# A change to a kernel

A Trainium2 kernel in raw Bass. Each change is traced through the code before it is run; then its result is given, and at the end why.

## The inputs

From the reference program:

~~~python
D_MODEL = 1024
BATCH = 1
SEQ = 512
DEPTH = 2
CHUNK = 64
N_MIXERS = 3
DEEPNORM_ALPHA = (2 * DEPTH) ** 0.25
DEEPNORM_BETA = (8 * DEPTH) ** -0.25
LN_EPS = 1e-5
RMS_EPS = 1e-6
NEG_INF = -1e30
GLA_HEADS = 4
GLA_DK = D_MODEL // 2 // GLA_HEADS
GLA_DV = D_MODEL // GLA_HEADS
GLA_GATE_RANK = 16
GLA_TAU = 16.0
GLA_HK = GLA_HEADS * GLA_DK
GLA_HV = GLA_HEADS * GLA_DV
RPA_HEADS = 16
RPA_HEAD_DIM = D_MODEL // RPA_HEADS
RPA_LEFT_CHUNKS = 8
RPA_BAND = (RPA_LEFT_CHUNKS + 1) * CHUNK
RPA_MAX_REL = 128
MLA_HEADS = 8
MLA_NOPE = 128
MLA_ROPE = 64
MLA_V = 128
MLA_Q_RANK = 384
MLA_KV_RANK = 256
MLA_QK = MLA_NOPE + MLA_ROPE
ROPE_BASE = 10000.0
Q_BLOCK = 128
FFN_HIDDEN = -(-8 * D_MODEL // (3 * 256)) * 256
N_GLA = len(range(0, DEPTH, N_MIXERS))
N_RPA = len(range(1, DEPTH, N_MIXERS))
N_MLA = len(range(2, DEPTH, N_MIXERS))
kernel_name = "hybrid_gla_chunkrel_mla_deepnorm"
_drawn_inputs = setup_inputs
def setup_inputs(seed: int = 0) -> dict:
    key = jax.random.key(seed)
    ks = jax.random.split(key, 20)
    D = D_MODEL
    gla_cols = 2 * GLA_HK + 2 * GLA_HV + GLA_GATE_RANK
    mla_cols = MLA_Q_RANK + MLA_KV_RANK + MLA_ROPE
    return {
        "x": jax.random.normal(ks[0], (BATCH, SEQ, D), jnp.float32),
        "gla_w_in": _w(ks[1], (N_GLA, D, gla_cols), D),
        "gla_w_gate_up": _w(ks[2], (N_GLA, GLA_GATE_RANK, GLA_HK), GLA_GATE_RANK),
        "gla_b_gate": 0.1 * jax.random.normal(ks[3], (N_GLA, GLA_HK), jnp.float32),
        "gla_norm_g": 1.0 + 0.02 * jax.random.normal(ks[4], (N_GLA, GLA_HV), jnp.float32),
        "gla_w_out": _w(ks[5], (N_GLA, GLA_HV, D), GLA_HV, DEEPNORM_BETA),
        "rpa_w_in": _w(ks[6], (N_RPA, D, 3 * D), D),
        "rpa_rel_bias": 0.5 * jax.random.normal(ks[7], (N_RPA, RPA_HEADS, 2 * RPA_MAX_REL + 1), jnp.float32),
        "rpa_w_out": _w(ks[8], (N_RPA, D, D), D, DEEPNORM_BETA),
        "mla_w_in": _w(ks[9], (N_MLA, D, mla_cols), D),
        "mla_q_norm_g": 1.0 + 0.02 * jax.random.normal(ks[10], (N_MLA, MLA_Q_RANK), jnp.float32),
        "mla_kv_norm_g": 1.0 + 0.02 * jax.random.normal(ks[11], (N_MLA, MLA_KV_RANK), jnp.float32),
        "mla_w_uq": _w(ks[12], (N_MLA, MLA_Q_RANK, MLA_HEADS * MLA_QK), MLA_Q_RANK),
        "mla_w_ukv": _w(ks[13], (N_MLA, MLA_KV_RANK, MLA_HEADS * (MLA_NOPE + MLA_V)), MLA_KV_RANK),
        "mla_w_out": _w(ks[14], (N_MLA, MLA_HEADS * MLA_V, D), MLA_HEADS * MLA_V, DEEPNORM_BETA),
        "ffn_w_in": _w(ks[15], (DEPTH, D, 2 * FFN_HIDDEN), D),
        "ffn_w_out": _w(ks[16], (DEPTH, FFN_HIDDEN, D), FFN_HIDDEN, DEEPNORM_BETA),
        "ln_g": 1.0 + 0.02 * jax.random.normal(ks[17], (DEPTH, 2, D), jnp.float32),
        "ln_b": 0.02 * jax.random.normal(ks[18], (DEPTH, 2, D), jnp.float32),
    }
def setup_inputs(seed=0):
    import zlib
    import numpy as np
    out = dict(_drawn_inputs(seed))
    spreads = {}
    factors = {'gla_b_gate': 6.384, 'gla_norm_g': 8.0, 'rpa_rel_bias': 2.886}
    for name, (base, spread) in spreads.items():
        noise = np.random.default_rng([zlib.crc32(name.encode()), seed]).standard_normal(out[name].shape)
        drawn = base * np.exp(spread * noise) if base else spread * noise
        out[name] = __import__('jax').numpy.asarray(drawn.astype(out[name].dtype))
    for name, factor in factors.items():
        out[name] = (out[name] * factor).astype(out[name].dtype)
    return out
~~~

## The kernel

This version passes the check below. Parts that the changes do not touch are left out, as marked.

~~~python
from contextlib import ExitStack
import numpy as np
import concourse.bass as bass
from concourse import mybir
F32 = mybir.dt.float32
F32R = mybir.dt.float32r
I32 = mybir.dt.int32
ALU = mybir.AluOpType
ACT = mybir.ActivationFunctionType
AX = mybir.AxisListType
P = 128
D_MODEL = 1024
SEQ = 512
# ... lines 14 to 20 left out
KD = D_MODEL // P
TILES = SEQ // P
HALF = 512
CHUNKS = SEQ // CHUNK
GLA_HEADS = 4
GLA_DK = D_MODEL // 2 // GLA_HEADS
GLA_DV = D_MODEL // GLA_HEADS
GLA_RANK = 16
LOW = 32
GLA_TAU = 16.0
GLA_HK = GLA_HEADS * GLA_DK
GLA_HV = GLA_HEADS * GLA_DV
# ... lines 33 to 39 left out
SLAB = 1024
RING = 4
# ... lines 42 to 56 stand in the diff
RPA_KQ = RPA_V + KD
# ... lines 58 to 71 left out
def place_of(n):
    for b in (FFN_IN[0], FFN_IN[1]):
        if b <= n < b + TAIL:
            return n - TAIL
        if b - TAIL <= n < b:
            return n + TAIL
    return n
# ... lines 79 to 91 left out
def raw_tables():
    slots, full, before, held, count = [], [], [], {}, [0] * (RAWS + MORE_RAWS)
    for pair in range(SLABS // 2):
        slot = pair % RAWS
        for f in range(DEPTH):
            q = pair - FFN_OUT[f] // 2
            if 0 <= q < DOWN // 2:
                slot = q % (RAWS + MORE_RAWS)
# ... lines 100 to 107 left out
def build_program(nc, a):
    ctx = ExitStack()
    with ctx:
        place = [(nc.sbuf_base + 31) // 32 * 32]
        def sb_at(name, shape, dt, offset):
            return nc.alloc_sbuf_tensor_at("s_" + name, shape, dt, offset=offset)
# ... lines 114 to 120 left out
        def sem(name):
            return ctx.enter_context(nc.semaphore(name))
        raw = sb("raw", [P, RAWS, 2, SLAB])
        w_hi = sb("w_hi", [P, RING, SLAB], F32R)
        s1_sum = sb_at("s1_sum", [P, RING, SLAB], F32, place[0])
        w_lo = sb("w_lo", [P, RING, SLAB], F32R)
        t_hi_at = place[0]
# ... lines 128 to 133 stand in the diff
        region = place[0]
        act_a = sb("act_a", [P, KF, SEQ])
        place[0] += 4 * KF * SEQ
        region_end = place[0]
        gate_at = place[0]
# ... lines 139 to 177 left out
        KB = 1024
# ... lines 179 to 188 left out
        def w_parts(n, cols):
            if n in w_early:
                return w_early[n][0][:, cols], w_early[n][1][:, cols]
            return w_hi[:, n % RING, cols], w_lo[:, n % RING, cols]
        SLOTS, FULL, HELD = raw_tables()
        more_raw = sb_at("more_raw", [P, MORE_RAWS, 2, SLAB], F32, t_lo_at)
        def raw_pair(slot):
            return raw[:, slot, :, :] if slot < RAWS else more_raw[:, slot - RAWS, :, :]
# ... lines 197 to 211 left out
        def halves_at(name, shape, hi, lo):
            return {"hi": sb_at(name + "_hi", shape, F32R, hi), "lo": sb_at(name + "_lo", shape, F32R, lo),
                    "sum": sb_at(name + "_sum", shape, F32, lo)}
# ... lines 215 to 221 left out
        EARLY_TOKS, LATE_TOKS = slice(0, SEQ // 2), slice(SEQ // 2, SEQ)
        get, at = carve(region, region_end)
        g_v = get("g_v", [P, TILES, D_MODEL])
        g_q = get("g_q", [P, GLA_HEADS, SEQ])
        g_ki = get("g_ki", [P, GLA_HEADS, SEQ])
        g_ke = get("g_ke", [P, GLA_HEADS, SEQ])
        rg_at = at[0]
        g_rg = get("g_rg", [P, TILES, D_MODEL])
# ... lines 230 to 234 left out
        g_am = get("g_am", [P, 2, GLA_HEADS * P])
# ... lines 236 to 241 stand in the diff
        g_e = get("g_e", [P, GLA_HEADS, SEQ])
        g_c = get("g_c", [P, GLA_HEADS, SEQ])
        get, _ = carve(kt_at, region_end)
        w_up = get("w_up", [GLA_RANK, GLA_HK])
        g_part = get("g_part", [P, SEQ])
        low_rows = get("low_rows", [P, SEQ], F32R)
        up_rows = get("up_rows", [P, GLA_HK], F32R)
        norm_g = sb_at("norm_g", [P, D_MODEL], F32, gate_at)
# ... lines 250 to 265 left out
        bank = [ctx.enter_context(nc.psum_tensor(f"bank{i}", [P, HALF], F32)) for i in range(8)]
        raw_full = [sem(f"raw_full{i}") for i in range(RAWS + MORE_RAWS)]
# ... lines 268 to 271 left out
        lo_done = sem("lo_done")
        slab_done = sem("slab_done")
# ... lines 274 to 277 left out
        h_full = sem("h_full")
# ... lines 279 to 308 left out
        copied = [sem(f"copied{n}") for n in range(2)]
# ... lines 310 to 337 stand in the diff
        ke_out = sem("ke_out")
# ... lines 339 to 381 left out
        GLA_Y_BANKS = [(4, 5), (2, 3), (4, 5), (0, 1)]
# ... lines 383 to 389 stand in the diff
        X_BLOCKS = [(slice(2, 3), slice(3, 4)), (slice(4, 6),), (slice(6, 8),)]
        SUM_BANKS = [{"a": (0, 1), "e": 4, "f": 5, "g": 3}, {"a": (6, 7), "e": 4, "f": 5, "g": 3}]
        DOWN_BANKS = [{"x": (6, 7), "y": (4, 5), "z": (0, 1), "w": (2, 3)}, {"x": (0, 1), "y": (4, 5), "z": (6, 7), "w": (2, 3)}]
        INTO = ("x", "z", "y", "x", "y", "x", "w")
        TAIL_FROM = JF - (2 * TAIL - 1)
        SOURCES = (("down", 0), ("down", 2), ("sums", 0), ("sums", 1), ("down", 3), ("sums", 2), ("sums", 3))
        SUM_STEPS = ((0, "down", 0), (0, "down", 1), (1, "sums", 0), (1, "down", 3),
                     (2, "down", 1), (2, "down", 3), (3, "sums", 1), (3, "down", 2))
        SUM_READY = {2: 2, 3: 4, 5: 6, 6: 8}
# ... lines 399 to 401 left out
        def blocks_of(n0, j):
            slot = (n0 + 2 * j) % RING
# ... lines 404 to 409 left out
        def parts_of(j):
            first, second = slice(0, SEQ // 2), slice(SEQ // 2, SEQ)
# ... lines 412 to 446 left out
        def _(sp):
            def load_pair(pair, slot):
                sp.dma_start(raw[:, slot, :, :], a["stream"][pair]).then_inc(raw_full[slot], 16)
            for i, (of_slab, j, cols) in enumerate(FIRST):
                if of_slab:
                    sp.dma_start(raw[:, 0, 0, cols], a["stream"][0][:, 0, cols]).then_inc(first_full[i], 16)
            sp.dma_start(raw[:, 0, 1, :], a["stream"][0][:, 1, :]).then_inc(raw_full[0], 16)
            sp.wait_ge(first_full[3], 16)
            load_pair(1, 1)
            sp.dma_start(wg_raw[:, :, :], a["w_gate_down"]).then_inc(small_full, 16)
            sp.dma_start(w_up[:, :], a["w_gate_up"]).then_inc(small_full, 16)
            sp.dma_start(b_gate[:, :], a["b_gate"]).then_inc(small_full, 16)
            for pair in range(RAWS, SLABS // 2):
                slot, n = SLOTS[pair], place_of(2 * pair)
                f = down_layer(n)
# ... lines 462 to 467 stand in the diff
                for p, j, blocks, at in down_runs(2 * (n - FFN_OUT[f])):
                    if slot >= RAWS:
                        sp.wait_ge(slab_done, FFN_OUT[f])
                    if p in SUM_READY:
                        sp.wait_ge(summed[f], 16 * SUM_READY[p])
                    array, which = SOURCES[p]
                    sp.dma_start(raw_pair(slot).rearrange("p a c -> p (a c)")[:, at * HALF:(at + blocks) * HALF],
                                 a[array][f, which, :, j * HALF:(j + blocks) * HALF]).then_inc(raw_full[slot], 16)
            for t in range(TILES - 1):
                sp.wait_ge(normed[3], t + 1)
                sp.dma_start(a["out"][t * P:(t + 1) * P, :], h[:, t, :]).then_inc(out_full, 16)
            for half in range(2):
                sp.wait_ge(normed[3], TILES + half)
                cols = slice(half * HALF, (half + 1) * HALF)
                sp.dma_start(a["out"][(TILES - 1) * P:, cols], h[:, TILES - 1, cols]).then_inc(out_full, 16)
            sp.wait_ge(out_full, 16 * (TILES + 1))
        @block.scalar
        def _(act):
            def split_hi(n):
                if n >= SLABS:
                    return
                pair = place_of(n) // 2
                act.wait_ge(raw_full[SLOTS[pair]], FULL[pair])
                before = n - 2 * RING if early_of(n - RING) is not None else n - RING
                if early_of(n) is not None:
                    if n < RPA_V:
                        act.wait_ge(inter_done, TILES - 1)
                    elif n < RPA_KQ:
                        act.wait_ge(op_lo[0], lo_parts_until(PRODUCTS - 1, 1))
                    else:
                        if early_of(n) == 0:
                            act.wait_ge(s_done, UNITS - PAIR_UNITS)
                        elif early_of(n) == 1:
                            act.wait_ge(s_done, UNITS)
                        elif early_of(n) == 2:
                            act.wait_ge(s_biased, UNITS)
                        else:
                            act.wait_ge(o_lo, RPA_PAIRS // 2)
                elif n >= RING:
                    act.wait_ge(slab_done, before + 1)
                cols, new = split_of(n)
                nc.scalar.activation(w_parts(n, cols)[0], raw_pair(SLOTS[pair])[:, n % 2, cols], ACT.Copy).then_inc(hi_done, new)
# ... lines 510 to 516 left out
            def load_gb(n):
                if n > 0:
                    act.wait_ge(normed[n - 1], TILES)
                act.dma_start(ln_gb[:, :, :], a["ln_gb"][n].partition_broadcast(P)).then_inc(gb_full, 16)
            def token_major(which, n0, bank_of, copy_out):
                for half in range(2):
                    for k in range(KD // 2):
                        n = n0 + half * (KD // 2) + k
                        split_hi(n + RING)
                    for t in range(TILES):
                        if t < TILES - 1:
                            act.wait_ge(tok_done[which], half * (TILES - 1) + t + 1)
                        else:
                            act.wait_ge(slab_done, n0 + (half + 1) * (KD // 2))
                        copy_out(half, t, bank[bank_of(half, t)]).then_inc(tok_out[which], 1)
# ... lines 532 to 709 left out
            for i in range(3):
                act.dma_start(x_t[:, 2 * i + 2:2 * i + 4, :], a["x_t"][:, 2 * i + 2:2 * i + 4, :]).then_inc(x_full[i], 16)
            for i, (of_slab, j, cols) in enumerate(FIRST):
                if of_slab:
                    act.wait_ge(first_full[i], 16)
                    nc.scalar.activation(w_hi[:, 0, cols], raw[:, 0, 0, cols], ACT.Copy).then_inc(first_hi, 1)
            act.wait_ge(first_hi, len(FIRST) // 2)
            for i in range(3):
# ... lines 718 to 720 left out
                for chunks in X_BLOCKS[i]:
                    nc.scalar.activation(t_hi[:, chunks, :], x_t[:, chunks, :], ACT.Copy).then_inc(x_hi, 1)
                if i > 0:
# ... lines 724 to 743 stand in the diff
            act.wait_ge(abs_done, GLA_HEADS)
# ... lines 745 to 773 stand in the diff
                    act.wait_ge(upd_done, t - 1)
                nc.scalar.activation(g_kt[:, t % 2, :], bank[5][:, :], ACT.Copy).then_inc(ke_out, 1)
# ... lines 776 to 967 left out
        def _(pool):
# ... lines 969 to 973 left out
            def split_lo(n):
                place = place_of(n)
                cols, new = split_of(n)
                hi, lo = w_parts(n, cols)
                pool.wait_ge(hi_done, place + 1)
                nc.gpsimd.tensor_tensor(lo, raw_pair(SLOTS[place // 2])[:, n % 2, cols], hi.bitcast(F32), ALU.subtract).then_inc(lo_done, new)
# ... lines 980 to 994 left out
            def block_sum(f, step):
                to, array, which = SUM_STEPS[step]
# ... lines 997 to 1002 left out
            def feed_forward(f, n0):
                def form_a22_low(i, j):
                    _, up_at, slot = blocks_of(n0, j)
# ... lines 1006 to 1025 left out
            nc.gpsimd.affine_select(out=causal[:, :, :], in_=causal[:, :, :], compare_op=ALU.is_ge, fill=0.0, base=0,
                                    pattern=[[0, GLA_HEADS], [1, P]], channel_multiplier=-1).then_inc(consts, 1)
# ... lines 1028 to 1050 stand in the diff
                nc.gpsimd.tensor_tensor(rstd_o[:, t, :], var_eps_o[:, t, :], minus_half[:, :], ALU.pow).then_inc(o_rstd, 1)
            for n in range(FFN_IN[0], FFN_IN[0] + TAIL):
                split_lo(n)
            out_projection(GLA_OUT, 0)
# ... lines 1055 to 1057 left out
            pool.wait_ge(lo_done, RPA_V + 1)
# ... lines 1059 to 1094 left out
        def _(dve):
# ... lines 1096 to 1100 left out
            def split_low(n):
                place = place_of(n)
                cols, new = split_of(n)
                hi, lo = w_parts(n, cols)
                dve.wait_ge(hi_done, place + 1)
                dve.wait_ge(lo_done, place)
                nc.vector.tensor_tensor(lo, raw_pair(SLOTS[place // 2])[:, n % 2, cols], hi.bitcast(F32), ALU.subtract).then_inc(lo_done, new)
# ... lines 1108 to 1355 left out
                    nc.vector.tensor_tensor(w_s32[j]["sum"][:, 0, :], raw[:, slot, 0, 0:HALF], raw[:, slot, 1, 0:HALF],
                                            ALU.subtract).then_inc(w_summed[f], 1)
# ... lines 1358 to 1362 left out
                    nc.vector.tensor_tensor(w_s32[j]["sum"][:, 1, :], s1_sum[:, up_at, 0:HALF], raw[:, slot, 0, 0:HALF],
                                            ALU.subtract).then_inc(w_summed[f], 1)
                    dve.wait_ge(w_summed[f], i * 8 + (4 * j + 3))
                    nc.vector.tensor_tensor(w_s4[j]["sum"][:, :], raw[:, slot, 0, HALF:], w_s32[j]["sum"][:, 1, :],
                                            ALU.subtract).then_inc(w_summed[f], 1)
# ... lines 1368 to 1375 left out
                    nc.vector.tensor_tensor(w_s32[j]["lo"][:, :, :], w_s32[j]["sum"][:, :, :], w_s32[j]["hi"][:, :, :].bitcast(F32),
                                            ALU.subtract).then_inc(form_lo[f], 1)
# ... lines 1378 to 1384 left out
                    nc.vector.tensor_tensor(w_s4[j]["lo"][:, :], w_s4[j]["sum"][:, :], w_s4[j]["hi"][:, :].bitcast(F32),
                                            ALU.subtract).then_inc(form_lo[f], 1)
# ... lines 1387 to 1439 left out
                    nc.vector.tensor_tensor(x_sums[name]["lo"][:, :, :], x_sums[name]["sum"][:, :, :],
                                            x_sums[name]["hi"][:, :, :].bitcast(F32), ALU.subtract).then_inc(x_sum_lo[f], 1)
# ... lines 1442 to 1479 left out
            def slab_low(n):
                dve.wait_ge(hi_done, n + 1)
                nc.vector.tensor_tensor(w_lo[:, n, :], raw[:, n // 2, n % 2, :], w_hi[:, n, :].bitcast(F32),
                                        ALU.subtract).then_inc(lo_done, 2 if n == 1 else 1)
            for i in range(3):
                if i == 0:
                    slab_low(1)
                for j, chunks in enumerate(X_BLOCKS[i]):
                    dve.wait_ge(x_hi, (i + 1 if i else j) + 1)
                    nc.vector.tensor_tensor(t_lo[:, chunks, :], x_t[:, chunks, :], t_hi[:, chunks, :].bitcast(F32),
                                            ALU.subtract).then_inc(x_lo, 1)
                if i > 0:
                    slab_low(i + 1)
# ... lines 1493 to 1514 stand in the diff
                    dve.wait_ge(x_lo, 4)
                    dve.wait_ge(first_by_dve, 6)
                nc.vector.tensor_scalar(g_c[:, hd, :], bank[hd][:, :], b_gate[:, hd:hd + 1], 0.0, ALU.add, ALU.min).then_inc(min_done, 1)
            dve.wait_ge(min_done, GLA_HEADS)
# ... lines 1519 to 1521 left out
            for hd in range(GLA_HEADS):
                nc.vector.tensor_tensor_scan(g_c[:, hd, :], keep[:, :], g_c[:, hd, :], 0.0, ALU.mult, ALU.add).then_inc(cum_done, 1)
            dve.wait_ge(cum_done, GLA_HEADS)
# ... lines 1525 to 1554 stand in the diff
                    dve.wait_ge(intra_done, t - 1)
# ... lines 1556 to 1746 left out
        def _(pe):
            def three(out, l_hi, l_lo, r_hi, r_lo, start, stop, skip=False):
                nc.tensor.matmul(out, l_hi, r_hi, start=start, stop=False, skip_group_check=skip)
                nc.tensor.matmul(out, l_hi, r_lo, start=False, stop=False, skip_group_check=skip)
                return nc.tensor.matmul(out, l_lo, r_hi, start=False, stop=stop, skip_group_check=skip)
# ... lines 1752 to 1867 left out
            def feed_forward(f, n0, ln):
# ... lines 1869 to 1891 left out
                def x_block(half, toks):
                    ks = slice(half * KD // 2, (half + 1) * KD // 2)
# ... lines 1894 to 1896 left out
                def pair(i, j, first):
# ... lines 1898 to 1925 left out
                    product(out_g, a22, x_block(0, LATE_TOKS), True).then_inc(multiplied[f], 1)
                    pe.wait_ge(form_lo[f], i * 8 + (4 * j + 4))
                    pe.wait_ge(copied[f], i * 6 + (3 * j + 3))
                    product(out_a, s4, x_block(1, LATE_TOKS), False).then_inc(slab_done, 2)
# ... lines 1930 to 1935 left out
            for _ in range(WARM):
# ... lines 1937 to 1971 stand in the diff
                    if hd == GLA_HEADS - 1:
                        last.then_inc(ke_turned, 1)
            def gla_scores(t, heads=range(GLA_HEADS)):
                toks = slice(t * P, (t + 1) * P)
                for hd in heads:
                    last = nc.tensor.matmul(bank[4][:, hd * P:(hd + 1) * P], g_ki[:, hd, toks], g_q[:, hd, toks],
                                            start=True, stop=True)
                    if hd == GLA_HEADS - 1:
                        last.then_inc(sc_done, 1)
# ... lines 1981 to 1998 left out
            def turn_y(t):
                pe.wait_ge(y_done, t + 1)
# ... lines 2001 to 2012 stand in the diff
                    if t >= 1:
# ... lines 2014 to 2018 left out
                    gla_scores(t + 1)
                else:
# ... lines 2021 to 2026 stand in the diff
                if t >= 1:
# ... lines 2028 to 2163 left out
            PIECES = {0: (0, 6), 2: (0, 3), 3: (0, 7)}
            FIRST_PIECES = {0: (0, 5), 2: (1, 4), 3: (0, 6)}
# ... lines 2166 to 2183 left out
            for r, (p, tiles) in enumerate(ROUNDS):
                for t in tiles:
                    scores(p, t)
                beside, behind = (FIRST_PIECES if p == 0 else PIECES)[tiles[0]]
# ... lines 2188 to 2234 left out
def _rows(w):
    return w.reshape(-1, P, SLAB)
def _token_major(w):
    return w.reshape(KD // 2, 2, P, 2, HALF).transpose(3, 0, 2, 1, 4).reshape(KD, P, SLAB)
def _paired(x, y):
    return np.stack([x, y], axis=1).reshape(-1, P, SLAB)
def kernel(x, gla_w_in, gla_w_gate_up, gla_b_gate, gla_norm_g, gla_w_out,
# ... lines 2242 to 2247 left out
    g_in = np.asarray(gla_w_in)[0]
    q_end, k_end = GLA_HK, 2 * GLA_HK
    v_end, r_end = k_end + GLA_HV, k_end + 2 * GLA_HV
    r_in = np.asarray(rpa_w_in)[0]
    ffn_in, ffn_out = np.asarray(ffn_w_in), np.asarray(ffn_w_out)
# ... lines 2253 to 2261 stand in the diff
        + ffn(1))
    assert stream.shape == (SLABS, P, SLAB)
    stream = stream[np.argsort([place_of(n) for n in range(SLABS)])]
    rel = np.asarray(rpa_rel_bias)[0]
    last = rel[:, 2 * RPA_MAX_REL:]
    arrays = {
# ... lines 2268 to 2273 stand in the diff
        "w_gate_up": np.ascontiguousarray(np.asarray(gla_w_gate_up)[0]),
        "b_gate": np.ascontiguousarray(np.asarray(gla_b_gate)[0].reshape(GLA_HEADS, P).T),
        "norm_g": np.ascontiguousarray(np.asarray(gla_norm_g)[0]),
        "rel_bias": np.ascontiguousarray(np.concatenate([rel, np.repeat(last, BIAS_ROW - rel.shape[1], axis=1)], axis=1)[:, ::-1]),
        "far_bias": np.ascontiguousarray(last[:, 0]),
        "ln_gb": np.ascontiguousarray(np.stack([np.asarray(ln_g), np.asarray(ln_b)], axis=2).reshape(2 * DEPTH, 2, D_MODEL)),
    }
    nc = bacc.Bacc("TRN2", target_bir_lowering=False, num_devices=1)
# ... lines 2282 to 2287 stand in the diff
    return r.results[0]["out"].reshape(1, SEQ, D_MODEL)
~~~

## The check

Each version is built for the chip and then run in the instruction-level simulator with its race detector on. The run must end, and the outputs must be finite and agree with the reference within bounds. A version can fail by a data race, a semaphore race, a deadlock, NaN or inf, wrong values, a read of memory that it has not written, or a refusal by the build. The simulator fills memory that was never written with NaN and refuses most reads of bytes that still belong to an earlier tile.

## Change 1, to the kernel above

~~~diff
--- before.py
+++ after.py
@@ -42,15 +42,16 @@
 RAWS = 2
 MORE_RAWS = 2
 GLA_V = 0
-GLA_R = GLA_V + KD
-GLA_QK = GLA_R + KD
-GLA_OUT = GLA_QK + 2 * GLA_HEADS
+GLA_QK = GLA_V + KD
+GLA_R = GLA_QK + 2 * GLA_HEADS
+GLA_OUT = GLA_R + 2 * 7
 FFN_IN = [GLA_OUT + KD, 0]
 JF = KF // 2
 PRODUCTS = 7
 BLOCKS = PRODUCTS * JF
 DOWN = -(-BLOCKS // 4) * 2
 SUM_BYTES = JF * HALF
+R_SUM_BYTES = KD // 2 * HALF
 LAST_SLAB = BLOCKS // 2
 FFN_OUT = [FFN_IN[0] + 2 * KF, 0]
 RPA_V = FFN_OUT[0] + DOWN
@@ -128,6 +129,7 @@
         t_hi = sb("t_hi", [P, KD, SEQ], F32R)
         t_lo_at = place[0]
         t_lo = sb("t_lo", [P, KD, SEQ], F32R)
+        h_at = place[0]
         h = sb("h", [P, TILES, D_MODEL])
         gb_at = place[0]
         ln_gb = sb("ln_gb", [P, 2, D_MODEL])
@@ -236,6 +238,9 @@
         get, _ = carve(rg_at, region_end)
         wg = get("wg", [P, KD, P], F32R)
         wg_raw = get("wg_raw", [P, KD, GLA_RANK])
+        qk_raw = sb_at("qk_raw", [P, 2, 2, SEQ], F32, rg_at)
+        r_ops = [halves_at(f"r_op{i}", [P, KD // 2, SEQ // 2], at_, at_ + 4 * KB)
+                 for i, at_ in enumerate((h_at, h_at + 8 * KB, gb_at))]
         get, _ = carve(on_at, region_end)
         x_t = get("x_t", [P, KD, SEQ])
         get, _ = carve(on_at, region_end)
@@ -310,28 +315,29 @@
         combined = [sem(f"combined{n}") for n in range(2)]
         gated = [sem(f"gated{n}") for n in range(2)]
         half_prod = [sem(f"half_prod{n}") for n in range(2)]
-        tok_done = [sem(f"tok_done{n}") for n in range(3)]
+        tok_done = {n: sem(f"tok_done{n}") for n in (0, 2)}
         tok_out = [sem(f"tok_out{n}") for n in range(3)]
-        wg_hi_done = sem("wg_hi_done")
-        wg_lo_done = sem("wg_lo_done")
-        up_hi_done = sem("up_hi_done")
-        up_lo_done = sem("up_lo_done")
+        rows_hi = sem("rows_hi")
+        rows_lo = sem("rows_lo")
         low_done = sem("low_done")
         low_part = sem("low_part")
         low_sum = sem("low_sum")
-        low_hi_done = sem("low_hi_done")
-        low_lo_done = sem("low_lo_done")
         up_done = sem("up_done")
         abs_done = sem("abs_done")
         min_done = sem("min_done")
         log_done = sem("log_done")
         cum_done = sem("cum_done")
-        centred_cum = sem("centred_cum")
-        ends_done = sem("ends_done")
-        rest_done = sem("rest_done")
+        gate_steps = sem("gate_steps")
         exps_done = sem("exps_done")
         rg_done = sem("rg_done")
+        qk_copied = sem("qk_copied")
         qk_scaled = sem("qk_scaled")
+        r_blocks = sem("r_blocks")
+        r_op_sum = sem("r_op_sum")
+        r_op_hi = sem("r_op_hi")
+        r_op_lo = sem("r_op_lo")
+        r_copied = sem("r_copied")
+        r_merged = sem("r_merged")
         zeroed = sem("zeroed")
         am_zeroed = sem("am_zeroed")
         ke_turned = sem("ke_turned")
@@ -383,7 +389,9 @@
         GLA_O_BANKS = [(2, 3), (0, 1), (2, 3), (0, 1)]
         GLA_U_BANKS = (6, 7)
         MIDDLE = P // 2 - 1
-        EARLY_R = 3
+        EARLY_QK = 3
+        R_BANKS = {"x": (0, 1), "y": (4, 5), "z": (6, 7), "w": (2, 3)}
+        R_QUARTERS = ((0, 0), (1, 0), (0, 1), (1, 1), (2, 1), (3, 1), (2, 0), (3, 0))
         KE_TOKENS = SEQ - P
         FIRST = [(True, 0, slice(0, HALF)), (False, 0, slice(0, SEQ)),
                  (True, 1, slice(HALF, SLAB)), (False, 1, slice(0, SEQ))]
@@ -462,6 +470,13 @@
                 if HELD[pair] is not None:
                     sp.wait_ge(hi_done, 2 * HELD[pair] + 2)
                     sp.wait_ge(lo_done, 2 * HELD[pair] + 2)
+                if GLA_R <= n < GLA_OUT:
+                    p = (n - GLA_R) // 2
+                    if p in SUM_READY:
+                        sp.wait_ge(r_blocks, 16 * SUM_READY[p])
+                    array, which = SOURCES[p]
+                    sp.dma_start(raw_pair(slot).rearrange("p a c -> p (a c)"), a["r_" + array][which]).then_inc(raw_full[slot], 16)
+                    continue
                 if f is None:
                     sp.dma_start(raw_pair(slot), a["stream"][pair]).then_inc(raw_full[slot], 16)
                     continue
@@ -724,20 +739,21 @@
                     split_hi(i + 1)
             act.wait_ge(small_full, 48)
             act.wait_ge(zeroed, 3)
-            nc.scalar.activation(wg[:, :, 0:GLA_RANK], wg_raw[:, :, :], ACT.Copy).then_inc(wg_hi_done, 1)
+            nc.scalar.activation(wg[:, :, 0:GLA_RANK], wg_raw[:, :, :], ACT.Copy).then_inc(rows_hi, 1)
             for group in (0, 2):
-                nc.scalar.activation(up_rows[group * LOW:group * LOW + GLA_RANK, :], w_up[:, :], ACT.Copy).then_inc(up_hi_done, 1)
+                nc.scalar.activation(up_rows[group * LOW:group * LOW + GLA_RANK, :], w_up[:, :], ACT.Copy).then_inc(rows_hi, 1)
             token_major(0, GLA_V, lambda half, t: 4 * half + t, lambda half, t, b: nc.scalar.activation(
                 g_v[:, t, half * HALF:(half + 1) * HALF], b[:, :], ACT.Copy))
             act.dma_start(norm_g[:, :], a["norm_g"].partition_broadcast(P)).then_inc(norm_full, 16)
-            act.dma_start(h[:, :, :], a["x"].rearrange("(t p) d -> p t d", p=P)).then_inc(h_full, 16)
-            load_gb(0)
+            for i in range(3):
+                act.wait_ge(r_op_sum, i + 1)
+                nc.scalar.activation(r_ops[i]["hi"][:, :, :], r_ops[i]["sum"][:, :, :], ACT.Copy).then_inc(r_op_hi, 1)
             act.wait_ge(low_done, 1)
             nc.scalar.activation(g_part[LOW:LOW + GLA_RANK, :], bank[0][0:GLA_RANK, :], ACT.Copy).then_inc(low_part, 1)
             act.wait_ge(low_sum, 1)
             for group in (0, 1):
                 nc.scalar.activation(low_rows[group * LOW:group * LOW + GLA_RANK, :], g_part[0:GLA_RANK, :],
-                                     ACT.Copy).then_inc(low_hi_done, 1)
+                                     ACT.Copy).then_inc(rows_hi, 1)
             for hd in range(GLA_HEADS):
                 act.wait_ge(up_done, hd + 1)
                 nc.scalar.activation(g_e[:, hd, :], bank[hd][:, :], ACT.Abs, bias=b_gate[:, hd:hd + 1]).then_inc(abs_done, 1)
@@ -745,29 +761,71 @@
             nc.scalar.activation(g_e[:, :, :], g_e[:, :, :], ACT.Exp, scale=-1.0).then_inc(act_step, 1)
             act.wait_ge(act_step, 1)
             nc.scalar.activation(g_e[:, :, :], g_e[:, :, :], ACT.Ln, bias=1.0).then_inc(log_done, 1)
-            for n in range(GLA_R, GLA_R + EARLY_R):
+            def copy_qk(hd, is_k):
+                act.wait_ge(slab_done, GLA_QK + 2 * hd + is_k + 1)
+                nc.scalar.activation(qk_raw[:, hd, is_k, :], bank[4 + 2 * hd + is_k][:, :], ACT.Copy).then_inc(qk_copied, 1)
+            for n in range(GLA_QK, GLA_QK + EARLY_QK):
                 split_hi(n + RING)
-            act.wait_ge(centred_cum, 1)
+            for hd in range(2):
+                for is_k in range(2):
+                    copy_qk(hd, is_k)
+            split_hi(GLA_QK + EARLY_QK + RING)
+            act.wait_ge(gate_steps, 1)
             nc.scalar.activation(g_q[:, :, :], g_e[:, :, :], ACT.Exp, scale=1.0 / GLA_TAU).then_inc(exps_done, 1)
             nc.scalar.activation(g_ki[:, :, :], g_e[:, :, :], ACT.Exp, scale=-1.0 / GLA_TAU).then_inc(exps_done, 1)
-            act.wait_ge(ends_done, 1)
+            act.wait_ge(gate_steps, 2)
             nc.scalar.activation(decay[:, :, :], ends[:, :, :], ACT.Exp, scale=1.0 / GLA_TAU).then_inc(exps_done, 1)
-            act.wait_ge(rest_done, 1)
+            act.wait_ge(gate_steps, 3)
             nc.scalar.activation(g_ke[:, :, 0:KE_TOKENS], g_c[:, :, 0:KE_TOKENS], ACT.Exp, scale=1.0 / GLA_TAU).then_inc(exps_done, 1)
-            for half in range(2):
-                for k in range(KD // 2):
-                    n = GLA_R + half * (KD // 2) + k
-                    if n >= GLA_R + EARLY_R:
-                        split_hi(n + RING)
-                for t in range(TILES):
-                    if t < TILES - 1:
-                        act.wait_ge(tok_done[1], half * (TILES - 1) + t + 1)
-                    else:
-                        act.wait_ge(slab_done, GLA_R + (half + 1) * (KD // 2))
-                    nc.scalar.activation(g_rg[:, t, half * HALF:(half + 1) * HALF],
-                                         bank[4 - 4 * half + t][:, :], ACT.Silu).then_inc(tok_out[1], 1)
-            for n in range(GLA_QK, GLA_OUT - 1):
-                split_hi(n + RING)
+            def r_split(first, end):
+                for slab in range(first, end):
+                    split_hi(GLA_R + slab)
+            def r_done(p):
+                act.wait_ge(slab_done, GLA_R + 2 * p + 2)
+            def r_copy(b, quarter):
+                t, half = R_QUARTERS[quarter]
+                nc.scalar.activation(g_rg[:, t, half * HALF:(half + 1) * HALF], bank[R_BANKS[b][t % 2]][:, :],
+                                     ACT.Copy).then_inc(r_copied, 1)
+            def r_silu(quarter):
+                t, half = R_QUARTERS[quarter]
+                act.wait_ge(r_merged, quarter + 1)
+                nc.scalar.activation(g_rg[:, t, half * HALF:(half + 1) * HALF], g_rg[:, t, half * HALF:(half + 1) * HALF],
+                                     ACT.Silu).then_inc(tok_out[1], 1)
+            r_split(0, 5)
+            r_done(0)
+            act.wait_ge(qk_scaled, 6)
+            r_copy("x", 0)
+            r_copy("x", 1)
+            r_split(5, 8)
+            r_silu(0)
+            r_silu(1)
+            r_split(8, 9)
+            r_done(2)
+            act.wait_ge(r_op_sum, 4)
+            nc.scalar.activation(r_ops[0]["hi"][:, :, :], g_rg[:, 2:4, 0:HALF].rearrange("p t (k c) -> p t k c", k=2),
+                                 ACT.Copy).then_inc(r_op_hi, 1)
+            r_copy("y", 4)
+            r_copy("y", 5)
+            r_split(9, 11)
+            r_done(3)
+            r_copy("x", 2)
+            r_copy("x", 3)
+            r_split(11, 14)
+            for n in range(GLA_OUT, GLA_OUT + 2):
+                split_hi(n)
+            r_silu(2)
+            r_silu(3)
+            r_done(5)
+            act.dma_start(h[:, :, :], a["x"].rearrange("(t p) d -> p t d", p=P)).then_inc(h_full, 16)
+            load_gb(0)
+            act.wait_ge(r_op_lo, 4)
+            r_copy("x", 6)
+            r_copy("x", 7)
+            r_silu(4)
+            r_silu(5)
+            split_hi(GLA_OUT + 2)
+            r_silu(6)
+            r_silu(7)
             def ke_tile_out(t):
                 act.wait_ge(ke_turned, t + 1)
                 if t >= 2:
@@ -1028,23 +1086,27 @@
             pool.wait_ge(consts, 6)
             nc.gpsimd.memset(keep[:, :].rearrange("p (t i) -> p t i", i=P)[:, :, 0:1], 0.0).then_inc(consts, 1)
             pool.wait_ge(lo_done, RING)
+            def r_block_sum(step):
+                to, array, which = SUM_STEPS[step]
+                if step:
+                    pool.wait_ge(r_blocks, 16 * step)
+                if step % 2:
+                    nc.gpsimd.dma_start(a["r_sums"][to], a["r_" + array][which], accum_op=ALU.add,
+                                        max_dma_last_dim=R_SUM_BYTES).then_inc(r_blocks, 16)
+                else:
+                    nc.gpsimd.dma_start(a["r_sums"][to], a["r_" + array][which], max_dma_last_dim=R_SUM_BYTES).then_inc(r_blocks, 16)
             for n in range(GLA_V, GLA_R):
                 split_lo(n + RING)
+                if n % 2 == 1:
+                    r_block_sum(n // 2)
             pool.wait_ge(norm_full, 16)
-            for k in range(KD // 2):
-                split_lo(GLA_R + k + RING)
-            for half in range(2):
-                for t in range(TILES):
-                    if half == 0 and t == 2:
-                        split_lo(GLA_R + KD // 2 + RING)
-                    cols = slice(half * HALF, (half + 1) * HALF)
-                    pool.wait_ge(tok_out[1], half * TILES + t + 1)
-                    nc.gpsimd.tensor_tensor(g_rg[:, t, cols], g_rg[:, t, cols], norm_g[:, cols], ALU.mult).then_inc(rg_done, 1)
-                if half == 0:
-                    for k in range(1, KD // 2):
-                        split_lo(GLA_R + KD // 2 + k + RING)
-            for n in range(GLA_QK, GLA_OUT):
-                split_lo(n + RING)
+            pool.wait_ge(lo_done, GLA_OUT)
+            for quarter, (t, half) in enumerate(R_QUARTERS):
+                cols = slice(half * HALF, (half + 1) * HALF)
+                pool.wait_ge(tok_out[1], quarter + 1)
+                nc.gpsimd.tensor_tensor(g_rg[:, t, cols], g_rg[:, t, cols], norm_g[:, cols], ALU.mult).then_inc(rg_done, 1)
+                if quarter % 2 == 1:
+                    split_lo(GLA_OUT + quarter // 2)
             for t in range(TILES):
                 pool.wait_ge(o_stats, t + 1)
                 own(nc.gpsimd.tensor_scalar(var_eps_o[:, t, :], mv_o[:, t, :, 1], LN_EPS, None, ALU.add))
@@ -1493,22 +1555,42 @@
             nc.vector.memset(wg[:, :, :].bitcast(F32), 0.0).then_inc(zeroed, 1)
             nc.vector.memset(low_rows[:, :].bitcast(F32), 0.0).then_inc(zeroed, 1)
             nc.vector.memset(up_rows[:, :].bitcast(F32), 0.0).then_inc(zeroed, 1)
-            dve.wait_ge(wg_hi_done, 1)
+            dve.wait_ge(rows_hi, 1)
             dve.wait_ge(zeroed, 3)
             nc.vector.tensor_tensor(wg[:, :, LOW:LOW + GLA_RANK], wg_raw[:, :, :], wg[:, :, 0:GLA_RANK].bitcast(F32),
-                                    ALU.subtract).then_inc(wg_lo_done, 1)
-            dve.wait_ge(up_hi_done, 2)
+                                    ALU.subtract).then_inc(rows_lo, 1)
+            dve.wait_ge(rows_hi, 3)
             for group in (1, 3):
                 nc.vector.tensor_tensor(up_rows[group * LOW:group * LOW + GLA_RANK, :], w_up[:, :],
-                                        up_rows[0:GLA_RANK, :].bitcast(F32), ALU.subtract).then_inc(up_lo_done, 1)
+                                        up_rows[0:GLA_RANK, :].bitcast(F32), ALU.subtract).then_inc(rows_lo, 1)
+            def x_half(second_k, toks):
+                return x_t[:, second_k * (KD // 2):(second_k + 1) * (KD // 2), toks]
+            r1, r2, r4 = (r_ops[i]["sum"][:, :, :] for i in range(3))
+            nc.vector.tensor_tensor(r1, x_half(0, LATE_TOKS), x_half(1, LATE_TOKS), ALU.subtract).then_inc(r_op_sum, 1)
+            dve.wait_ge(r_op_sum, 1)
+            nc.vector.tensor_tensor(r2, r1, x_half(0, EARLY_TOKS), ALU.subtract).then_inc(r_op_sum, 1)
+            dve.wait_ge(r_op_sum, 2)
+            nc.vector.tensor_tensor(r4, r2, x_half(1, EARLY_TOKS), ALU.add).then_inc(r_op_sum, 1)
+            for t in range(2):
+                ks = slice(2 * t, 2 * t + 2)
+                last = nc.vector.tensor_tensor(g_rg[:, 2 + t, 0:HALF].rearrange("p (k c) -> p k c", k=2), x_t[:, ks, EARLY_TOKS],
+                                               x_t[:, ks, LATE_TOKS], ALU.subtract)
+            last.then_inc(r_op_sum, 1)
+            dve.wait_ge(r_op_sum, 4)
+            def r_op_low(i, src):
+                nc.vector.tensor_tensor(r_ops[i]["lo"][:, :, :], src, r_ops[i]["hi"][:, :, :].bitcast(F32),
+                                        ALU.subtract).then_inc(r_op_lo, 1)
+            for i in range(3):
+                dve.wait_ge(r_op_hi, i + 1)
+                r_op_low(i, r_ops[i]["sum"][:, :, :])
             dve.wait_ge(low_part, 1)
             nc.vector.tensor_tensor(g_part[0:GLA_RANK, :], bank[0][LOW:LOW + GLA_RANK, :], g_part[LOW:LOW + GLA_RANK, :],
                                     ALU.add).then_inc(low_sum, 1)
             dve.wait_ge(low_sum, 1)
-            dve.wait_ge(low_hi_done, 2)
+            dve.wait_ge(rows_hi, 5)
             for group in (2, 3):
                 nc.vector.tensor_tensor(low_rows[group * LOW:group * LOW + GLA_RANK, :], g_part[0:GLA_RANK, :],
-                                        low_rows[0:GLA_RANK, :].bitcast(F32), ALU.subtract).then_inc(low_lo_done, 1)
+                                        low_rows[0:GLA_RANK, :].bitcast(F32), ALU.subtract).then_inc(rows_lo, 1)
             for hd in range(GLA_HEADS):
                 dve.wait_ge(abs_done, hd + 1)
                 if hd == 0:
@@ -1525,30 +1607,62 @@
             cum = g_c[:, :, :].rearrange("p h (t i) -> p (h t) i", i=P)
             nc.vector.tensor_tensor(g_e[:, :, :].rearrange("p h (t i) -> p (h t) i", i=P), cum,
                                     cum[:, :, MIDDLE:MIDDLE + 1].to_broadcast([P, GLA_HEADS * TILES, P]),
-                                    ALU.subtract).then_inc(centred_cum, 1)
-            dve.wait_ge(centred_cum, 1)
+                                    ALU.subtract).then_inc(gate_steps, 1)
+            dve.wait_ge(gate_steps, 1)
             nc.vector.tensor_tensor(ends[:, :, :], g_e[:, :, :].rearrange("p h (t i) -> p h t i", i=P)[:, :, 0:TILES - 1, P - 1],
                                     g_c[:, :, :].rearrange("p h (t i) -> p h t i", i=P)[:, :, 1:TILES, MIDDLE],
-                                    ALU.add).then_inc(ends_done, 1)
-            dve.wait_ge(ends_done, 1)
+                                    ALU.add).then_inc(gate_steps, 1)
+            dve.wait_ge(gate_steps, 2)
             for hd in range(GLA_HEADS):
                 last = nc.vector.tensor_tensor(g_c[:, hd, 0:KE_TOKENS].rearrange("p (t i) -> p t i", i=P),
                                                ends[:, hd, :].unsqueeze(2).to_broadcast([P, TILES - 1, P]),
                                                g_e[:, hd, 0:KE_TOKENS].rearrange("p (t i) -> p t i", i=P), ALU.subtract)
-            last.then_inc(rest_done, 1)
+            last.then_inc(gate_steps, 1)
             dve.wait_ge(exps_done, 4)
+            def qk_of(hd, is_k):
+                return qk_raw[:, hd, is_k, :] if hd < 2 else bank[4 + 2 * (hd % 2) + is_k][:, :]
             def scale_q(hd):
-                nc.vector.scalar_tensor_tensor(out=g_q[:, hd, :], in0=bank[4 + 2 * (hd % 2)][:, :], scalar=GLA_DK ** -0.5,
+                nc.vector.scalar_tensor_tensor(out=g_q[:, hd, :], in0=qk_of(hd, 0), scalar=GLA_DK ** -0.5,
                                                in1=g_q[:, hd, :], op0=ALU.mult, op1=ALU.mult).then_inc(qk_scaled, 1)
             def scale_k(hd):
-                b_k = bank[5 + 2 * (hd % 2)]
-                nc.vector.tensor_tensor(g_ke[:, hd, 0:KE_TOKENS], b_k[:, 0:KE_TOKENS], g_ke[:, hd, 0:KE_TOKENS],
+                nc.vector.tensor_tensor(g_ke[:, hd, 0:KE_TOKENS], qk_of(hd, 1)[:, 0:KE_TOKENS], g_ke[:, hd, 0:KE_TOKENS],
                                         ALU.mult).then_inc(qk_scaled, 1)
-                nc.vector.tensor_tensor(g_ki[:, hd, :], b_k[:, :], g_ki[:, hd, :], ALU.mult).then_inc(qk_scaled, 1)
+                nc.vector.tensor_tensor(g_ki[:, hd, :], qk_of(hd, 1), g_ki[:, hd, :], ALU.mult).then_inc(qk_scaled, 1)
             for hd in range(GLA_HEADS):
-                for i, scale_part in enumerate((scale_k, scale_q) if hd == GLA_HEADS - 1 else (scale_q, scale_k)):
-                    dve.wait_ge(slab_done, GLA_QK + 2 * hd + i + 1)
+                for i, scale_part in enumerate((scale_q, scale_k)):
+                    if hd < 2:
+                        dve.wait_ge(qk_copied, 2 * hd + i + 1)
+                    else:
+                        dve.wait_ge(slab_done, GLA_QK + 2 * hd + i + 1)
                     scale_part(hd)
+            def r_low(first, end):
+                for slab in range(first, end):
+                    split_low(GLA_R + slab)
+            def r_add(quarter, first, second, op):
+                t, half = R_QUARTERS[quarter]
+                out = g_rg[:, t, half * HALF:(half + 1) * HALF]
+                first, second = (out if b is None else bank[R_BANKS[b][t % 2]][:, :] for b in (first, second))
+                nc.vector.tensor_tensor(out, first, second, op).then_inc(r_merged, 1)
+            dve.wait_ge(lo_done, GLA_R + RING)
+            r_low(4, 7)
+            dve.wait_ge(slab_done, GLA_R + 4)
+            dve.wait_ge(r_copied, 2)
+            r_add(0, None, "z", ALU.add)
+            r_add(1, None, "z", ALU.add)
+            r_low(7, 10)
+            dve.wait_ge(r_op_hi, 4)
+            r_op_low(0, g_rg[:, 2:4, 0:HALF].rearrange("p t (k c) -> p t k c", k=2))
+            r_low(10, 14)
+            dve.wait_ge(slab_done, GLA_R + 10)
+            dve.wait_ge(r_copied, 6)
+            r_add(2, "y", None, ALU.subtract)
+            r_add(3, "y", None, ALU.subtract)
+            dve.wait_ge(r_copied, 8)
+            r_add(4, None, "x", ALU.subtract)
+            r_add(5, None, "x", ALU.subtract)
+            dve.wait_ge(slab_done, GLA_R + 14)
+            r_add(6, None, "w", ALU.add)
+            r_add(7, None, "w", ALU.add)
             def mask_scores(t):
                 dve.wait_ge(sc_done, t + 1)
                 if t >= 2:
@@ -1937,35 +2051,59 @@
                 nc.tensor.matmul(bank[7][:, 0:2 * P], g_am[:, 0, 0:P], g_am[:, 0, P:3 * P], start=True, stop=True)
             nc.tensor.matmul(bank[7][:, 0:P], g_am[:, 0, 0:P], g_am[:, 0, P:2 * P], start=True, stop=True)
             token_major(0, GLA_V, lambda half, t: 4 * half + t)
-            pe.wait_ge(wg_lo_done, 1)
+            pe.wait_ge(rows_lo, 1)
             pe.wait_ge(tok_out[0], 1)
             for k in range(KD):
                 nc.tensor.matmul(bank[0][:, :], wg[:, k, :], t_hi[:, k, :], start=(k == 0), stop=False)
                 last = nc.tensor.matmul(bank[0][:, :], wg[:, k, :], t_lo[:, k, :], start=False, stop=(k == KD - 1))
             last.then_inc(low_done, 1)
             def gate_up():
-                pe.wait_ge(up_lo_done, 2)
-                pe.wait_ge(low_lo_done, 2)
+                pe.wait_ge(rows_lo, 3)
+                pe.wait_ge(rows_lo, 5)
                 pe.wait_ge(tok_out[0], TILES)
                 for hd in range(GLA_HEADS):
                     nc.tensor.matmul(bank[hd][:, :], up_rows[:, hd * GLA_DK:(hd + 1) * GLA_DK], low_rows[:, :],
                                      start=True, stop=True).then_inc(up_done, 1)
-            def r_free(half, t):
-                if half == 0:
-                    pe.wait_ge(tok_out[0], TILES + t + 1)
-                else:
-                    pe.wait_ge(abs_done, t + 1)
-                    pe.wait_ge(min_done, t + 1)
-            token_major(1, GLA_R, lambda half, t: 4 - 4 * half + t, r_free, beside=gate_up)
             for hd in range(GLA_HEADS):
-                for is_k in ((1, 0) if hd == GLA_HEADS - 1 else (0, 1)):
-                    n = GLA_QK + 2 * hd + (1 - is_k if hd == GLA_HEADS - 1 else is_k)
+                for is_k in range(2):
+                    n = GLA_QK + 2 * hd + is_k
                     pe.wait_ge(lo_done, place_of(n) + 1)
                     if hd < 2:
-                        pe.wait_ge(tok_out[1], 2 * hd + is_k + 1)
+                        pe.wait_ge(tok_out[0], TILES + 2 * hd + is_k + 1)
                     else:
-                        pe.wait_ge(qk_scaled, 3 * (hd - 2) + 1 + 2 * is_k)
+                        pe.wait_ge(qk_copied, 2 * (hd - 2) + is_k + 1)
                     columns_piece(n, 4 + 2 * (hd % 2) + is_k, range(KD)).then_inc(slab_done, 1)
+                    if n == GLA_QK:
+                        gate_up()
+            def r_operand(p):
+                if p in (0, 1, PRODUCTS - 1):
+                    ks = slice(0, KD // 2) if p == 0 else slice(KD // 2, KD)
+                    toks = LATE_TOKS if p == PRODUCTS - 1 else EARLY_TOKS
+                    return t_hi[:, ks, toks], t_lo[:, ks, toks]
+                op = r_ops[(p - 2) % 3]
+                return op["hi"][:, :, :], op["lo"][:, :, :]
+            for p in range(PRODUCTS):
+                if p == 0:
+                    pe.wait_ge(abs_done, GLA_HEADS)
+                    pe.wait_ge(min_done, GLA_HEADS)
+                if p == 1:
+                    pe.wait_ge(qk_scaled, 3 * GLA_HEADS)
+                if 2 <= p <= 5:
+                    pe.wait_ge(r_op_lo, p - 1)
+                if 3 <= p <= 5:
+                    pe.wait_ge(r_copied, 2 * (p - 2))
+                op_hi_, op_lo_ = r_operand(p)
+                for j in range(KD // 2):
+                    n = GLA_R + 2 * p + j // 2
+                    if j % 2 == 0:
+                        pe.wait_ge(lo_done, place_of(n) + 1)
+                    for i in range(2):
+                        toks = slice(i * P, (i + 1) * P)
+                        last = three(bank[R_BANKS[INTO[p]][i]][:, :], op_hi_[:, j, toks], op_lo_[:, j, toks],
+                                     *w_parts(n, slice(j % 2 * HALF, (j % 2 + 1) * HALF)),
+                                     INTO[p] not in INTO[:p] and j == 0, j == KD // 2 - 1, True)
+                    if j % 2:
+                        last.then_inc(slab_done, 1)
             def turn_ke(t, heads=range(GLA_HEADS)):
                 for hd in heads:
                     last = nc.tensor.transpose(bank[5][:, hd * P:(hd + 1) * P], g_ke[:, hd, t * P:(t + 1) * P], ident[:, :])
@@ -2001,12 +2139,9 @@
                 turn(GLA_YT, t, g_on, GLA_Y_BANKS)
             pe.wait_ge(consts, 7)
             pe.wait_ge(tok_out[0], 2 * TILES)
-            pe.wait_ge(qk_scaled, 3 * GLA_HEADS - 1)
+            pe.wait_ge(r_merged, 4)
             turn_ke(0)
-            gla_scores(0, range(GLA_HEADS - 1))
-            pe.wait_ge(qk_scaled, 3 * GLA_HEADS)
-            gla_scores(0, (GLA_HEADS - 1,))
-            pe.wait_ge(tok_out[1], 2 * TILES)
+            gla_scores(0)
             for t in range(TILES):
                 if t + 1 < TILES:
                     pe.wait_ge(ke_out, t + 1)
@@ -2021,6 +2156,8 @@
                     pe.wait_ge(sc_masked, TILES)
                     turn_y(0)
                 pe.wait_ge(sc_masked, t + 1)
+                if t == 0:
+                    pe.wait_ge(r_merged, 2 * TILES)
                 if t >= 2:
                     pe.wait_ge(o_raw, 2 * (t - 1))
                 intra(t)
@@ -2253,9 +2390,8 @@
     def ffn(i):
         return [_paired(_columns(ffn_in[i][:, :FFN]), _columns(ffn_in[i][:, FFN:])), np.zeros((DOWN, P, SLAB), np.float32)]
     g_qk = _paired(_columns(g_in[:, :q_end]), _columns(g_in[:, q_end:k_end]))
-    g_qk = np.concatenate([g_qk[:-2], g_qk[:-3:-1]])
     stream = np.concatenate(
-        [_token_major(g_in[:, k_end:v_end]), _token_major(g_in[:, v_end:r_end]), g_qk, _rows(np.asarray(gla_w_out)[0])]
+        [_token_major(g_in[:, k_end:v_end]), g_qk, np.zeros((GLA_OUT - GLA_R, P, SLAB), np.float32), _rows(np.asarray(gla_w_out)[0])]
         + ffn(0)
         + [_token_major(r_in[:, 2 * D_MODEL:]),
            _paired(_columns(r_in[:, D_MODEL:2 * D_MODEL]), _columns(r_in[:, :D_MODEL])), _rows(np.asarray(rpa_w_out)[0])]
@@ -2268,6 +2404,8 @@
         "stream": np.ascontiguousarray(stream.reshape(SLABS // 2, 2, P, SLAB).transpose(0, 2, 1, 3)),
         "down": np.ascontiguousarray(np.stack([
             w.reshape(JF, 2, P, 2, HALF).transpose(1, 3, 2, 0, 4).reshape(4, P, JF * HALF) for w in ffn_out])),
+        "r_down": np.ascontiguousarray(
+            g_in[:, v_end:r_end].reshape(2, KD // 2, P, 2, HALF).transpose(0, 3, 2, 1, 4).reshape(4, P, KD // 2 * HALF)),
         "x": np.ascontiguousarray(x2),
         "x_t": np.ascontiguousarray(x2.T.reshape(KD, P, SEQ).transpose(1, 0, 2)),
         "w_gate_down": np.ascontiguousarray(g_in[:, r_end:].reshape(KD, P, GLA_RANK).transpose(1, 0, 2)),
@@ -2282,6 +2420,7 @@
     aps = {n: nc.dram_tensor(n, v.shape, mybir.dt.from_np(v.dtype), kind="ExternalInput").ap() for n, v in arrays.items()}
     aps["bias_rows"] = nc.dram_tensor("bias_rows", (RPA_HEADS, P, BIAS_ROW), F32, kind="Internal").ap()
     aps["sums"] = nc.dram_tensor("sums", (DEPTH, 4, P, JF * HALF), F32, kind="Internal").ap()
+    aps["r_sums"] = nc.dram_tensor("r_sums", (4, P, KD // 2 * HALF), F32, kind="Internal").ap()
     aps["out"] = nc.dram_tensor("out", (SEQ, D_MODEL), F32, kind="ExternalOutput").ap()
     build_program(nc, aps)
     r = run_bass_kernel_spmd(nc, [arrays], core_ids=[0])
~~~

### Trace

1. Hunks in order.
 - Layout: GLA_V=0, GLA_QK=8, GLA_R=16 with 14 slabs, GLA_OUT=30, FFN_IN[0]=38 (was 32).
 - `h_at` is recorded. `qk_raw` (8 KiB) is placed at `rg_at`. Three `r_ops` (8 KiB each) lie over `h` and `ln_gb`.
 - Semaphores merge into `rows_hi`, `rows_lo`, `gate_steps`; new `r_*` and `qk_copied`; `tok_done` becomes a dict.
 - SP: R pairs load from `r_down`/`r_sums`.
 - ACT: operand splits, QK copies, R copies and Silu; the `h` and `ln_gb` loads move later.
 - Pool: DRAM block sums; a new gate order.
 - DVE: operand sums, lows, slab lows, merges.
 - PE: QK first, then seven R products in banks 0-7; the score waits change.
 - Host: `r_down`, `r_sums`, and zeros for the R slabs.

2. Algebra. With A = tokens x K halves and B = K x column halves, `r_down` index is 2*K-half + column-half. The sums are s0=B00+B01, s1=s0+B11, s2=B01+B11, s3=s1+B10. The operands are A00, A01, A10-A11, A10-A11-A00, that plus A01, A00-A10, A11.
 - Quarters 0,1: x+z = A00B00+A01B10.
 - Quarters 2,3: y-x = P2+P4-P0-P3 = A00B01+A01B11.
 - Quarters 4,5: P2-(P0+P3+P5) = A10B01+A11B11.
 - Quarters 6,7: P0+P3+P5+P6 = A10B00+A11B10.
 All four blocks are right, signs included.

3. DRAM sums. Each step waits `r_blocks` for 16*step, so one DMA is in flight at a time. Step 2 reads sums0 after two completions. SP waits 32 for p=2, 64 for p=3, 96 for p=5 and 128 for p=6, and no later step writes what it reads. Accumulation is issued from gpsimd, as the Trainium skill demands of accumulating DMAs. Source and target rows are both 2048 elements, the size of one raw pair.

4. Operand memory. Each half is 4*256*4 = 4 KiB, so two ops fill `h` (16 KiB) and one fills `ln_gb` (8 KiB). p=2..5 use ops 0,1,2,0. Does ACT overwrite op 0 too soon? `r_done(2)` precedes the second hi write, and DVE's low waits `r_op_hi` 4. Does the `h` load hit a live operand? It follows `r_done(5)`, after the last use of any op.

5. `x_t` shares `on_at` with `g_e` and `g_c`. Could Abs overwrite it while DVE still sums? DVE waits `r_op_sum` 4 before its later `rows_lo` increments, PE's `gate_up` waits `rows_lo` 5, and Abs waits `up_done`. The order holds transitively.

6. `g_rg` region. `wg` plus `wg_raw` takes 4.5 KiB from `rg_at`; the A00-A10 scratch lies in tiles 2,3, from 8 KiB up, so it is apart. `qk_raw` covers the first 8 KiB, over `wg`. `copy_qk` waits `slab_done` 9, which follows PE's low-rank product, and that product waited for DVE's `rows_lo`. ACT's first R copies into those bytes follow `act.wait_ge(qk_scaled, 6)`, exactly the three scales of heads 0 and 1. Copies 6,7 overwrite the scratch only after `act.wait_ge(r_op_lo, 4)`.

7. Merged counters. `rows_hi` is all ACT: 1 + 2 + 2, waited at 1, 3, 5. `rows_lo` is all DVE: 1 + 2 + 2, waited at 1, 3, 5. `gate_steps` is all DVE, 1 to 3. The increments come from one FIFO engine each. These cannot be met by the wrong increment.

8. `lo_done` has two producers. Pool splits slabs 4..19; DVE waits 20, then `split_low` does 20..29, each with `dve.wait_ge(lo_done, place)`. Pool resumes after `pool.wait_ge(lo_done, GLA_OUT)`, 30. The hand-off is ordered both ways.

9. ACT's split order: 4..11 in `token_major`, 12..14, 15, 16..20, 21..23, 24, 25..26, 27..29, 30, 31, 32. It has no hole. Slab 33's hi is in left-out lines, as it was before: the old loop also ended at GLA_OUT+2.

10. Deadlock through the R phase. Split 20 needs `slab_done` 17, the first half of p=0, which needs lo 16 from Pool. Splits 21..23 need 18..20, that is p=0 and p=1, with lows 16..19 from Pool; p=1 needs `qk_scaled` 12, before which DVE waits on nothing from R. DVE lows 20..22 then precede its merges 0,1, and ACT waits for those only after splitting 23.
 Middle: split 26 needs slab 22 of p=3, which has `r_copied` 2 and low 22. Splits 28,29 need p=4, which needs `r_copied` 4, already issued. Split 30 needs p=5's first half: `r_copied` 6, `r_op_lo` 4 and low 26, all of them earlier on ACT or reachable on DVE.
 Last: split 32 needs 29, and p=6 depends on lows 28,29, finished before DVE waits `r_copied` 6. Raw pair k waits for the halves of pair k-2, each reachable; no cycle appears.

11. PSUM. x=(0,1) waits `abs_done` and `min_done` 4. z and y wait `qk_scaled` 12. w=(2,3) is covered by the same Abs waits. p=3, 4, 5 wait 2, 4, 6 copies, so no partial is overwritten before its copy. Merges 4,5 read x after `r_copied` 8, when ACT has finished and p=6 uses w. The start flag is set only at an accumulator's first product, over separate banks; the PSUM page permits a synchronised mid-group read. `turn_ke(0)` and `gla_scores(0)` take banks 5 and 4 after `r_merged` 4, past the y merges; `intra(0)` takes 2,3 after `r_merged` 8.

12. Gate order. Tiles 0..3 have both halves after `rg_done` 3, 4, 7, 8. The old order completed them at 5, 6, 7, 8. A consumer left at the old TILES+t+1 counts would still be safe; the consumer's line itself is left out.

13. Operand shapes. `r_ops[0]["hi"][:, :, :]` is [128,4,256] while its source rearranged is [128,2,2,256]; the DVE low mixes the same two forms. Is that legal? Each covers 1024 elements per partition in the same order with at most three free dims, which fits the three 3-D patterns the Trainium skill gives for the tensor_tensor layout. Whether the builder insists on equal shapes is not shown. This remains a possible refusal. The merges take at most one PSUM input each.

14. Downstream offsets. FFN_IN[0] is now 2 mod 4 and an odd pair. The printed `slot = (n0 + 2 * j) % RING`, `n % RING` and `SLOTS[...]` follow the shift. FFN_OUT[0]=82 makes pair 40 and q=0 share raw slot 0; `HELD` is computed by left-out lines, so that point rests on them. Pool's four GLA_OUT lows (30..33) followed by `FFN_IN[0]` tail lows match the place order if TAIL is 4.

15. Weighing. No printed line yields a certain fault. The riskiest new access is the A00-A10 scratch inside `g_rg`, overwritten by the last x copies; `act.wait_ge(r_op_lo, 4)` closes it. Residual doubt lies in the mixed-rank operands (build refusal) and in hidden parity use in the FFN. The forecast is that the version passes.

Verdict before the run: it passes the check (chance of passing: 77 in 100).

### Result

The version passed the check. It also gave the right result on a Trainium2 chip.

## Why change 1 passed

A near version failed with a data race:

~~~text
PsumBankConflict: PSUM bank conflict (core 0): Activation READ(bank0) and the earlier DVE READ(bank0) both use PSUM bank 0, partitions 0-31, and nothing orders them: the earlier instruction is DVE instruction #76 and engine Activation is only synchronized with DVE instructions through #75.
Prior Instruction I-3076 : DVE TensorTensor wait:S[slab_done]>=28 out=[dt.float32@s_g_rg_146_set+2560:[[4096, 128], [1, 512]]] in=[dt.float32@s_g_rg_146_set+2560:[[4096, 128], [1, 512]], dt.float32@bank0_set:[[512, 128], [1, 512]]] op=AluOpType.subtract  update:S[r_merged]++1
[cut]
~~~

From that version to this one:

~~~diff
--- before.py
+++ after.py
@@ -1658,9 +1658,8 @@
             r_add(2, "y", None, ALU.subtract)
             r_add(3, "y", None, ALU.subtract)
-            dve.wait_ge(slab_done, GLA_R + 12)
+            dve.wait_ge(r_copied, 8)
             r_add(4, None, "x", ALU.subtract)
             r_add(5, None, "x", ALU.subtract)
             dve.wait_ge(slab_done, GLA_R + 14)
-            dve.wait_ge(r_copied, 8)
             r_add(6, None, "w", ALU.add)
             r_add(7, None, "w", ALU.add)
~~~

The tightest place is DVE's merge of quarters 4 and 5. `r_add(4, None, "x", ALU.subtract)` reads bank 0 while ACT's `r_copy("x", 6)`, which waits `r_done(5)`, needs the same bank. Both become possible once product 5 is done, and `slab_done` 28 (GLA_R + 12) orders neither against the other.

The passing version puts `dve.wait_ge(r_copied, 8)` before `r_add(4)`, so both ACT copies of x are complete first. The eighth increment also implies product 5, because ACT waited `r_done(5)`.

The near version had `dve.wait_ge(slab_done, GLA_R + 12)` there and moved the `r_copied` wait below the merges. Its message names DVE I-3076, waiting `S[slab_done]>=28`, with output offset 2560 (tile 2, columns from 512: quarter 4) and input bank 0. Against it stands an ACT read of bank 0, by the code most likely `r_copy("x", 6)`, since the message does not print that instruction.

Two reads suffice: the PSUM page gives ScalarE-read with VectorE-read on one bank and quadrant as a collision, and the message enforces that rule.

The trace in hindsight. The forecast was right. Step 11 decided it: "Merges 4,5 read x after `r_copied` 8" names the line that matters, though step 15 ranked the `g_rg` scratch as riskier.

Step 10 is false in "before which DVE waits on nothing from R": DVE first waits `r_op_hi` up to 3, for R operand halves. ACT makes these before any R product, so no cycle follows.

Steps 9, 12 and 14 rest partly on left-out lines, as does step 10's raw-pair rule. The result settles step 13's doubt about operand ranks and step 14's about the shifted FFN slots.

To carry over. When two engines evacuate or merge the same PSUM accumulator, check that their accesses are ordered against each other, reads included; a wait on the matmuls alone orders neither reader against the other.
